# A change to a kernel

A Trainium2 kernel in Tile. Each change is traced through the code before it is run; then its result is given, and at the end why.

## The inputs

From the reference program:

~~~python
D_MODEL = 1024
BATCH = 1
SEQ = 1024
DEPTH = 1
DEC_BATCH = 8
DEC_SEQ = 16
PAST_LEN = 256
CHUNK = 64
WINDOW = 128
WINDOW_CHUNKS = WINDOW // CHUNK
HEAD_DIM = 64
N_HEADS = 16
N_KV_HEADS = 4
Q_PER_KV = N_HEADS // N_KV_HEADS
D_ATTN = N_HEADS * HEAD_DIM
D_KV = N_KV_HEADS * HEAD_DIM
SCALE = HEAD_DIM ** -0.5
SSM_HEADS = 16
SSM_HEAD_DIM = 64
SSM_GROUPS = 4
HEADS_PER_GROUP = SSM_HEADS // SSM_GROUPS
SSM_STATE = 128
D_SSM = SSM_HEADS * SSM_HEAD_DIM
CONV_WIDTH = 4
CONV_DIM = D_SSM + 2 * SSM_GROUPS * SSM_STATE
D_MIX = D_ATTN + D_SSM
IN_SPLITS = (D_ATTN, D_ATTN + D_KV, D_ATTN + 2 * D_KV, D_ATTN + 2 * D_KV + D_SSM,
             D_ATTN + 2 * D_KV + D_SSM + CONV_DIM)
D_IN = D_ATTN + 2 * D_KV + D_SSM + CONV_DIM + SSM_HEADS
D_FF = -(-8 * D_MODEL // (3 * 256)) * 256
EPS = 1e-6
kernel_name = 'hymba_swa_sink_ssd_stream_step'
_first_inputs = setup_inputs
_narrow_inputs = setup_inputs
~~~

The reference program's inputs, by name, type and shape:

~~~text
x_prompt: float32 [1, 1024, 1024]
x_sample: float32 [8, 16, 1024]
cache_k: float32 [1, 8, 128, 4, 64]
cache_v: float32 [1, 8, 128, 4, 64]
state_conv: float32 [1, 8, 3, 2048]
state_ssm: float32 [1, 8, 16, 64, 128]
ln1_g: float32 [1, 1024]
w_in: float32 [1, 1024, 4624]
conv_w: float32 [1, 4, 2048]
conv_b: float32 [1, 2048]
dt_bias: float32 [1, 16]
a_log: float32 [1, 16]
d_skip: float32 [1, 16]
ssm_norm_w: float32 [1, 1024]
sinks: float32 [1, 16]
w_out: float32 [1, 2048, 1024]
ln2_g: float32 [1, 1024]
w_gate: float32 [1, 1024, 2816]
w_up: float32 [1, 1024, 2816]
w_down: float32 [1, 2816, 1024]
final_g: float32 [1024]
~~~

## The kernel

This version passes the check below. Parts that the changes do not touch are left out, as marked.

~~~python
from contextlib import ExitStack
import numpy as np
import concourse.bass as bass
from concourse import mybir
F32 = mybir.dt.float32
F32R = mybir.dt.float32r
AF = mybir.ActivationFunctionType
ALU = mybir.AluOpType
AX = mybir.AxisListType
PSUM = bass.MemoryType.PSUM
EPS = 1e-6
NEG = -1.0e30
T = 1152
NK = 8
NFF = 22
NB = 384
# ... lines 17 to 25 stand in the diff
    return ap.to_broadcast(list(shape))
def width(ap):
    return int(np.prod(ap.shape[1:]))
class Task:
    def __init__(self, gen, prio, at):
        self.gen, self.prio, self.ends, self.at = gen, prio, {}, at
        self.engine, self.bufs, self.after, self.loose = None, None, None, False
# ... lines 33 to 39 stand in the diff
        self.sched, self.key, self.real, self.cost = sched, key, real, cost
    def __getattr__(self, name):
        f = getattr(self.real, name)
        def call(*a, **k):
            args = [x.tensor.name for x in list(a) + list(k.values()) if hasattr(x, "tensor")]
            out = k.get("out", a[0] if a else None).tensor.name
            self.sched.charge(self.key, self.cost(name, a, k), args, out)
# ... lines 47 to 55 left out
def gpsimd_cost(name, a, k):
    out = k.get("out", a[0] if a else None)
    n = width(out)
    if k.get("op") == ALU.pow:
        return 0.3 + 0.165 * n
    return {"tensor_copy": 0.1 + 3.5e-3 * n, "tensor_scalar": 0.155 + 0.84e-3 * n, "memset": 0.1 + 0.5e-3 * n}.get(
        name, 0.15 + 2.1e-3 * n)
class Sched:
# ... lines 64 to 77 stand in the diff
        self.cur = was
    def end(self):
        return max(list(self.cur.ends.values()) + [self.cur.at])
    def charge(self, e, cost, args=(), out=None):
        c = self.cur
        start = max([self.free[e], c.ready(e)] + [self.wrote.get((e, x), 0.0) for x in args])
        if out is not None:
            self.wrote[e, out] = start + cost + LAG
        self.free[e] = c.ends[e] = start + cost
    def release(self, name, n=1, after=0.0):
        self.slots[name] += [self.end() + after] * n
    def advance(self, t):
        try:
            want = next(t.gen)
        except StopIteration:
            self.tasks.remove(t)
            return
        want = want if isinstance(want, tuple) else (want,)
        t.engine, t.bufs, t.after, t.loose = (want + (None, None, False)[len(want) - 1:])
    def estimate(self, t):
# ... lines 98 to 102 left out
        for k, n in (t.bufs or {}).items():
# ... lines 104 to 106 left out
            early = max(early, sorted(s)[n - 1])
        best = None
        for e, cost in (t.engine if isinstance(t.engine, dict) else {t.engine: 0.0}).items():
            est = max(early, self.free[e], 0.0 if t.loose else t.ready(e))
            if best is None or est + cost < best[0]:
                best = (est + cost, est, e)
        return best[1], best[2], early
    def issue(self):
        while self.tasks:
            best = None
            for t in self.tasks:
                e = self.estimate(t)
                if e is not None:
                    key = (e[0], t.prio)
                    if best is None or key < best[0]:
                        best = (key, t, e)
            if best is None:
                raise RuntimeError("no task can go on")
            _, t, (est, e, early) = best
            for k, n in (t.bufs or {}).items():
                s = self.slots[k]
                s.sort()
                del s[:n]
            if t.loose:
                t.ends, t.at = {}, 0.0
            t.at = max(t.at, est if e == "x" else early)
            t.engine = e
            self.cur = t
            self.advance(t)
            self.cur = None
class Kernel(Sched):
    def __init__(self, tc, io):
        super().__init__()
        self.tc, self.nc, self.io = tc, tc.nc, io
        self.done = {}
# ... lines 142 to 146 left out
    def scalar_cost(self, name, a, k):
        n = width(k.get("in_", a[1] if len(a) > 1 else None))
        func, t = k.get("func"), 0.0
        if func in (AF.Exp, AF.Silu) and func != self.table:
            self.table, t = func, 1.3
        src = k["in_"] if "in_" in k else a[1]
        return t + (0.05 if src.tensor.name.startswith(("mm", "mx")) else 0.095) + n * 0.83e-3 + 0.095 * (("accum_out" in k) + any(hasattr(k.get(x), "tensor") for x in ("bias", "scale")))
    def dma(self, out, in_, nbytes=None):
        n = nbytes or int(np.prod(out.shape)) * 4
# ... lines 156 to 167 stand in the diff
        self.mm(out, l(0), r(1), False, False)
        self.mm(out, l(1), r(0), False, stop)
    def set(self, key):
        self.done[key] = self.end()
    def after(self, *keys):
        def f():
            ts = [self.done.get(k) for k in keys]
            return None if None in ts else max(ts) + HOP
        return f
    def tile(self, pool, shape, tag, dt=F32, full=None, bufs=None):
        return pool.tile(list(shape), dt, tag=tag, name=tag, padded_shape=None if full is None else list(full),
                         bufs=bufs)
    def bank(self, kind="mx"):
        return (self.psd if kind == "mm" else self.psm).tile([128, 512], F32, tag=kind, name=kind)
    def weight_order(self):
        io, order = self.io, []
# ... lines 184 to 198 left out
    def weights(self):
        self.wt, self.wnext = {}, 0
        self.done["ws", -1] = 0.0
        for i, (ap, kind) in enumerate(self.weight_order()):
            yield "d", dict(raw=1), self.after(("xs",)) if i == 1 else None, True
            n = 1088 if kind == "z0" else 1024
            raw = self.tile(self.rawp, [128, n], "raw", full=[128, 1088])
            self.dma(raw, ap)
            self.spawn(self.split_w(i, raw, n), self.cur.prio)
    def split_w(self, i, raw, n):
# ... lines 209 to 217 left out
        h, at = n // 2, self.end() + HOP
        for c in (slice(0, h), slice(h, None)):
# ... lines 220 to 222 left out
            end = max(self.end(), 0.0 if c.start == 0 else end)
        self.cur.at = end
# ... lines 225 to 231 left out
    def copy(self, out, in_, bufs=None, after=None):
# ... lines 233 to 245 left out
        ps = self.bank()
# ... lines 247 to 259 left out
        ds = [self.tile(self.np, [128, 128], "diag", bufs=3) for _ in range(3)]
# ... lines 261 to 263 left out
        ps = self.bank()
# ... lines 265 to 270 left out
    def add(self, x, y, after=None):
        n = width(x)
        yield {"g": 0.15 + 2.1e-3 * n, "v": PAR["av"] + 1.04e-3 * n}, None, after
        (self.g if self.cur.engine == "g" else self.v).tensor_tensor(out=x, in0=x, in1=y, op=ALU.add)
    def norm1(self, b, xs=None):
        n, t, total = NB, BLOCKS[b]["t0"], []
        for k in range(NK):
# ... lines 278 to 283 left out
            if (k % 4 if b == 0 else k) == 0:
                yield "s", None, None if xs is None else self.after(("x0", k))
                total.append(self.tile(self.np, [128, n], "total", bufs=2))
# ... lines 287 to 289 left out
                sq = self.tile(self.xp, [128, n], "sq", bufs=BUFS["sq"])
# ... lines 291 to 318 left out
            v = self.tile(self.xp, [128, n], "sq", bufs=BUFS["sq"])
# ... lines 320 to 330 left out
            v = self.tile(self.xp, [128, n], "sq", bufs=BUFS["sq"])
# ... lines 332 to 347 left out
        pack = cp.tile([128, CONSTS["end"]], F32, name="pack")
# ... lines 349 to 369 left out
        ps = self.bank(kind)
# ... lines 371 to 377 left out
    def evac(self, b, out, ps, o, **kw):
        n = width(out)
        src, r = ps[:, o:o + n], self.rs[:, o:o + n]
        if kw:
            src, r = src.rearrange("p (c t) -> p c t", **kw), r.rearrange("p (c t) -> p c t", **kw)
        if b == 0:
            yield "v", None, self.after(("norm1", 0))
            self.v.tensor_tensor(out=out, in0=src, in1=r, op=ALU.mult)
        else:
            yield from self.copy(out, src)
    def attn_set(self, b, P, last):
        blk = BLOCKS[b]
        n, samp, npr = NB, blk["samp"], blk["npr"]
# ... lines 391 to 396 left out
        key, kind = ("P", b, P), "mx" if b == P == 0 else "mm"
        units = npr // 64 + 2 * samp
        self.left[key] = units + 1
        def post_q(r):
            def f(ps):
                yield from self.evac(b, qt[:, 0:npr // 64, r], ps, 0, t=64)
                if samp:
                    yield "v", None, self.cur.at
                    self.v.tensor_copy(qs[:, :, r], ps[:, npr:n].rearrange("p (b t) -> p b t", b=8))
                self.release(kind)
# ... lines 407 to 434 left out
    def unit_done(self, key, what):
        self.left[key] -= 1
        if not self.left[key]:
            self.release(what)
            self.set(key)
# ... lines 440 to 444 left out
        ps = self.bank()
# ... lines 446 to 456 left out
    def softmax(self, nb, scores, neg, sink, p, banks):
        v, s = self.v, self.s
        yield "v"
        nsm, nm, den, es = (self.tile(self.sp, [128, nb], f"{x}{nb}", bufs=4) for x in ("nsm", "nm", "den", "es"))
        for ps, lo, cnt in scores:
# ... lines 462 to 466 left out
        for ps, lo, cnt in scores:
            for j in range(cnt):
                s.activation(out=p[i], in_=ps[:, j], func=AF.Exp, bias=nm[:, i:i + 1], scale=0.125,
                             accum_out=den[:, i:i + 1])
# ... lines 471 to 477 left out
    def attn_unit(self, b, P, cl, qt, kt, vv, key):
# ... lines 479 to 482 left out
        ks = 128 + 64 * cl - 64 * (nk - 1)
# ... lines 484 to 497 left out
        segs, k = [], 0
# ... lines 499 to 503 left out
        parts, pts = [], []
        yield "t", dict(mx=2, pt=2)
        for h in range(2):
            ps = self.bank()
            pt = self.tile(self.ap, [128, 512], "pt", bufs=BUFS["pt"])
# ... lines 509 to 514 left out
        for i, (k0, w, vt_i, p0) in enumerate(segs):
            o = i * 256
            for h, (ps, pt) in enumerate(pts):
                yield from self.copy(pt[p0:p0 + w, o:o + 256], ps[0:w, o:o + 256])
                parts.append((h, i, vv[p0:p0 + w, vt_i, 64 * h:64 * h + 64], pt[p0:p0 + w, o:o + 256]))
# ... lines 520 to 527 stand in the diff
        yield from self.split(m[:, 0], m[:, 1], po[:, 0:256])
        self.release("mx")
        self.unit_done(key, "qkv")
        yield "d"
        self.dma(self.mixa[P][:, pos * 512:(pos + 1) * 512].bitcast(F32), m.rearrange("p a c -> p (a c)").bitcast(F32))
        self.release("mo")
        self.set(("mixa", P, pos))
    def attn_sample(self, P, half, qs, kt, vt, key):
        yield "t", dict(mx=2, pt=1, po=1), self.after(key + ("vt",))
        po, ps = self.bank(), self.bank()
        vn = self.tile(self.ap, [16, 4, 128], "pt", full=[128, 4, 128], bufs=BUFS["pt"])
# ... lines 539 to 546 left out
    def attn_stream(self, P, half, j, qs, kt, vn, po, key):
        io, v, s = self.io, self.v, self.s
        bt, made = 4 * half + j, self.end()
        yield "d", dict(kv=1), None, True
        ks = self.tile(self.ap, [128, 144], "ks", bufs=BUFS["kv"])
        self.dma(ks[:, 0:128], io["cache_k"][P][:, bt])
        cv = self.tile(self.ap, [128, 128], "cv", bufs=BUFS["kv"])
        self.dma(cv, io["cache_v"][P][:, bt])
        yield "v"
        v.tensor_copy(ks[:, 128:144], kt[:, 384 + 16 * bt:400 + 16 * bt])
        yield "t", dict(mx=1, p=1), max(made, self.after(key + ("k",))())
        ps = self.bank()
# ... lines 559 to 565 stand in the diff
        yield "t", dict(mx=1, pt=1)
        ps = self.bank()
        self.tr(ps[:, 0:128], p[:, 0:128])
        self.tr(ps[0:16, 128:256], p[:, 128:144])
        self.release("p")
        pt = self.tile(self.ap, [128, 256], "pt", full=[128, 512], bufs=BUFS["pt"])
        yield from self.copy(pt[:, 0:128], ps[:, 0:128])
# ... lines 573 to 582 stand in the diff
        if self.left[key + (half,)]:
            return
        self.release("pt")
        yield "s", dict(mo=1)
        m = self.tile(self.ap, [128, 2, 4, 64], "mo", F32R, bufs=BUFS["mo"])
# ... lines 588 to 596 left out
        self.release("mo")
        self.set(("mixa", P, pos))
    def ssm_set(self, b, g, last):
        blk = BLOCKS[b]
        n, nt, samp, npr = NB, 3, blk["samp"], blk["npr"]
# ... lines 602 to 644 stand in the diff
            dtr = self.tile(self.dp, [128, nt, 16], "dtr")
        def post_z(tl, ps):
            zs = act[:, zo + tl * 256:zo + tl * 256 + 256]
            yield "s", None, self.after(("norm1", 0))
            if b == 0:
                s.activation(out=zs, in_=ps[:, 0:256], func=AF.Copy, scale=self.rtok[:, 2 * tl:2 * tl + 1])
# ... lines 651 to 662 left out
        for tl in range(nt):
# ... lines 664 to 666 left out
            for k in range(NK):
                if k % 2 == 0:
                    yield "t"
                self.mm3(ps[:, 0:zw], lambda s: us[k][:, s, tl * 128:(tl + 1) * 128], lambda s: wz[k // 4][:, s, k % 4],
                         k == 0, k == NK - 1)
# ... lines 672 to 697 stand in the diff
        yield "v", None, after
        self.v.tensor_scalar(out=out, in0=tap(0), scalar1=wv[:, 0:1], scalar2=self.convb[:, ct:ct + 1],
                             op0=ALU.mult, op1=ALU.add)
        for i in range(1, 4):
            yield "v"
            self.v.scalar_tensor_tensor(out=out, in0=tap(i), scalar=wv[:, i:i + 1], in1=out, op0=ALU.mult, op1=ALU.add)
    def make_dt(self, b, x):
        blk, dp, v, s = BLOCKS[b], self.dp, self.v, self.s
# ... lines 706 to 712 stand in the diff
        yield "s"
        s.activation(out=e, in_=e, func=AF.Exp)
        yield "v"
        v.tensor_scalar(out=r, in0=e, scalar1=2.0, scalar2=None, op0=ALU.add)
        v.reciprocal(out=r, in_=r)
        v.tensor_tensor(out=r, in0=r, in1=e, op=ALU.mult)
# ... lines 719 to 726 left out
        da, ncs, ecs, dec, dtd = new("da"), new("ncs"), new("ecs"), new("dec"), new("dtd")
# ... lines 728 to 734 left out
        for ps, lp, ls in ((cs, self.tri, self.btri), (mid, self.mid, self.btri), (suf, self.suf, self.bsuf),
                           (tot, self.ones, None)):
# ... lines 737 to 740 left out
        csb = new("csb")
# ... lines 742 to 752 left out
        pt = self.bank()
        self.tr(pt[0:w, 0:128], f(csb))
        ct = self.tile(dp, [128, 128], "ct", bufs=1)
# ... lines 756 to 762 left out
        if samp:
# ... lines 764 to 768 left out
            pd = self.bank()
            self.mm(pd[:, 0:128], self.ones, dm.rearrange("p h b -> p (h b)"))
            yield "s"
            sdec = self.tile(dp, [128, 16, 8], "sdec", bufs=1)
            s.activation(out=sdec.rearrange("p h b -> p (h b)"), in_=pd[:, 0:128], func=AF.Exp)
            self.release("mx")
# ... lines 775 to 781 stand in the diff
        first = b == 0 and tl == 0
# ... lines 783 to 803 stand in the diff
            self.tr(px[:, j * 128:(j + 1) * 128], col(j))
        xv = px[:, 0:256].rearrange("p (h c) -> p h c", h=4)
        xd, xe, y = (self.tile(self.gp, [128, 4, 64], x, bufs=2) for x in ("xd", "xe", "y"))
        bt = self.tile(self.gp, [128, 128], "bt", bufs=2)
        tp = self.end() + HOP
# ... lines 809 to 821 stand in the diff
        v.tensor_tensor(out=y, in0=xv, in1=bc(self.rows16[:, 32 + 4 * g:36 + 4 * g, None], [128, 4, 64]), op=ALU.mult)
        self.release("mx")
        if samp:
            bes = []
            for e in range(2):
# ... lines 827 to 843 stand in the diff
                self.mm(py[:, 256:512], col(3), self.h[g])
            yield "t", dict(mx=1)
            ph = self.bank()
            self.mm(ph[:, 0:256], bt, xe.rearrange("p h c -> p (h c)"))
            self.spawn(self.next_state(b, g, tl, ph, hs, d, num), self.cur.prio)
        tp = self.end()
        if not first:
            yield "v"
            yo = self.tile(self.gp, [128, 4, 64], "yo", bufs=2)
            v.tensor_tensor(out=yo, in0=py[:, 256:512].rearrange("p (h c) -> p h c", h=4),
                            in1=bc(d["ecs"][:, tl, hs, None], [128, 4, 64]), op=ALU.mult)
            v.tensor_tensor(out=y, in0=y, in1=yo, op=ALU.add)
        yield "v"
        yf = y.rearrange("p h c -> p (h c)")
# ... lines 858 to 867 stand in the diff
        self.g.tensor_tensor(out=ss, in0=ss, in1=self.mhalf[:, 0:1], op=ALU.pow)
        yield "v"
        v.scalar_tensor_tensor(out=yf, in0=yf, scalar=ss, in1=nw, op0=ALU.mult, op1=ALU.mult)
        yield "t", dict(mx=1)
        pt = self.bank()
        for j in range(2):
            self.tr(pt[:, j * 128:(j + 1) * 128], yf[:, j * 128:(j + 1) * 128])
        yield "s", dict(ms=1)
        m = self.tile(self.gp, [128, 2, 2, 2, 64], "ms", F32R, bufs=2)
# ... lines 877 to 885 stand in the diff
                 m.rearrange("p a s j c -> p (a s j c)").bitcast(F32))
# ... lines 887 to 897 stand in the diff
        yield "v"
        if b == 0 and tl == 0:
            v.tensor_copy(hn, ph[:, 0:256])
        else:
            v.tensor_tensor(out=hn.rearrange("p (h c) -> p h c", h=4), in0=hn.rearrange("p (h c) -> p h c", h=4),
                            in1=bc(d["dec"][:, tl, hs, None], [128, 4, 64]), op=ALU.mult)
            v.tensor_tensor(out=hn, in0=hn, in1=ph[:, 0:256], op=ALU.add)
        self.release("mx")
        self.set(("h", g, num))
# ... lines 907 to 924 stand in the diff
            for i in range(4):
                keys = ([("mixa", i, c) for c in range(c0, c0 + nch)] if i < 2
                        else [("mixs", 2 * i - 4 + g, c) for c in range(3 * b, 3 * b + 3) for g in range(2)])
                yield "d", dict(mix=1), self.after(*keys), True
                t = pool.tile([128, 3072], F32R, tag="mix", name="mix", bufs=BUFS["mix"])
# ... lines 930 to 962 left out
            x = self.tile(self.x3p, [128, NB], "x3", bufs=BUFS["x3"])
# ... lines 964 to 979 left out
    def sq_add(self, key, total, x, ct):
# ... lines 981 to 983 left out
        else:
            yield "s", dict(sg=1)
            sq = self.tile(self.yp, [128, NB], "sg", bufs=BUFS["sg"])
# ... lines 987 to 996 left out
            v = self.tile(self.yp, [128, NB], "un2", bufs=BUFS["un2"])
# ... lines 998 to 1010 left out
        self.hs[f] = h
# ... lines 1012 to 1024 left out
    def swish(self, f, b, h, pg, pu):
        n, t = NB, b * NB
        yield "s", dict(sg=1)
        sg = self.tile(self.yp, [128, n], "sg", bufs=BUFS["sg"])
# ... lines 1029 to 1035 left out
    def down(self, f0):
        n = NB
        iw = [self.w(), self.w()]
        last = f0 == NFF - 2
# ... lines 1040 to 1065 left out
        for ct in range(NK):
# ... lines 1067 to 1074 left out
    def stream(self):
        for b in range(3):
            for i, (kind, j) in enumerate(SETS):
                last = i == len(SETS) - 1
# ... lines 1079 to 1085 left out
        c, cm = self.late, ExitStack()
# ... lines 1087 to 1107 left out
    def close_mixers(self):
        keys = [("G", b, i) for b in range(3) for k, i in SETS if k == "G"]
# ... lines 1110 to 1120 left out
    def opened(self, stack, name, bufs=1, **kw):
        return stack.enter_context(self.tc.tile_pool(name=name, bufs=bufs, reuse_waits="tile", **kw))
    def run(self):
        tc, nc = self.tc, self.nc
        self.engines()
        self.left, self.us, self.dts, self.mix, self.u2, self.hs = {}, [[], [], []], {}, {}, {}, {}
        base, self.mixers, self.proj, self.late = (ExitStack() for _ in range(4))
        with base:
# ... lines 1129 to 1131 left out
            self.csd = [dr.tile([48, 128], F32, name=f"csd{b}") for b in range(3)]
# ... lines 1133 to 1143 left out
            self.kc = [cp.tile([128, 128], F32, name=f"kc{i}") for i in range(2)]
            self.vc = [cp.tile([128, 128], F32, name=f"vc{i}") for i in range(2)]
            self.hp, self.dp, self.gp = self.opened(m, "ssmp"), self.opened(m, "dp", 2), self.opened(m, "gp")
# ... lines 1147 to 1153 stand in the diff
                self.spawn(self.first_rows(), 1, 0.0)
                self.spawn(self.stream(), 1 << 30, 0.0)
                self.issue()
# ... lines 1157 to 1163 stand in the diff
def layout_in(inp):
    f = lambda a: np.ascontiguousarray(a)
    A = {k: np.asarray(v) for k, v in inp.items()}
    d = {}
    x = np.concatenate([A["x_prompt"][0, :640], A["x_sample"].reshape(128, 1024), A["x_prompt"][0, 640:]], axis=0)
# ... lines 1169 to 1177 left out
    cc = kp(w[:, 4096:4608]).reshape(8, 128, 4, 128).transpose(2, 1, 0, 3).reshape(4, 1, 128, 1024)
# ... lines 1179 to 1195 left out
    le = i[:, None] <= i[None, :]
    same = i[:, None] // 16 == i[None, :] // 16
    d["tri"] = le.astype(np.float32)
    d["btri"] = (le & same).astype(np.float32)
    m = 63
    d["mid"] = ((le & (i[:, None] > m)).astype(np.float32)
                - (~le & (i[:, None] <= m)).astype(np.float32))
    d["suf"] = (~le).astype(np.float32)
    d["bsuf"] = (~le & same).astype(np.float32)
    d["negm"] = np.where(le, 0.0, NEG).astype(np.float32)
    d["nbm"] = np.where(le & same, 0.0, NEG).astype(np.float32)
    par = (i[:, None] // 16 % 2 == np.arange(2)[None, :]).astype(np.float32)
    bm = (i[:, None] // 16 == np.arange(8)[None, :]).astype(np.float32)
    d["parity"] = f(np.concatenate([par, bm], axis=1))
    gain = lambda a: a.reshape(8, 128).T
    d["gains"] = f(np.concatenate([gain(A["ln1_g"][0]), gain(A["ln2_g"][0]), gain(A["final_g"])], axis=1))
    def chan(a):
# ... lines 1213 to 1216 left out
        return np.concatenate([xs, bs, cs], axis=-2).reshape(*lead, 16, 128)
    d["convw"] = f(chan(A["conv_w"][0]).transpose(2, 1, 0).reshape(128, 64))
    d["convb"] = f(chan(A["conv_b"][0]).T)
# ... lines 1220 to 1226 stand in the diff
    d["sink_s"] = f(np.broadcast_to(s, (8, 16, 2)).reshape(128, 2))
    r = np.concatenate([A["dt_bias"][0], A["a_log"][0], A["d_skip"][0]])
    d["rows16"] = f(np.broadcast_to(r, (128, 48)))
    d["gains"] = f(d["gains"])
    d["consts"] = f(np.concatenate([d.pop(k) for k in list(CONSTS)[:-1]], axis=1))
    d["normw"] = f(np.broadcast_to(A["ssm_norm_w"][0], (128, 1024)))
# ... lines 1233 to 1235 left out
def layout_out(o):
# ... lines 1237 to 1239 left out
    def kv(a):
        t = a.transpose(2, 0, 1).reshape(256, 4, 64)
        return f(t[:128].reshape(1, 1, 128, 4, 64)), f(t[128:].reshape(1, 8, 16, 4, 64))
    kp, ks = kv(o["k_out"])
    vp, vs = kv(o["v_out"])
    c = o["conv_out"].reshape(128, 4, 4, 9, 3).transpose(3, 4, 1, 2, 0)
# ... lines 1246 to 1252 stand in the diff
    import concourse.tile as tile
    from concourse.bass_utils import run_bass_kernel_spmd
    arrays = layout_in(inputs)
    nc = bacc.Bacc("TRN2", target_bir_lowering=False, num_devices=1)
    io = {n: nc.dram_tensor(n, a.shape, mybir.dt.from_np(a.dtype), kind="ExternalInput").ap()
          for n, a in arrays.items()}
    for n, s in OUTS.items():
        io[n] = nc.dram_tensor(n, s, F32, kind="ExternalOutput").ap()
# ... lines 1261 to 1264 left out
~~~

## The check

Each version is built for the chip and then run in the instruction-level simulator with its race detector on. The run must end, and the outputs must be finite and agree with the reference within bounds. A version can fail by a data race, a semaphore race, a deadlock, NaN or inf, wrong values, a read of memory that it has not written, or a refusal by the build. The simulator fills memory that was never written with NaN and refuses most reads of bytes that still belong to an earlier tile. Tile gives a tile its slot at its first write; tiles of one tag take their slots in the order in which the code first writes them, while other ready work may be reordered; a deadlock over slots is found when the kernel is built.

## Change 1, to the kernel above

~~~diff
--- before.py
+++ after.py
@@ -17,9 +17,10 @@
 BLOCKS = (dict(t0=0, npr=384, c0=0, samp=False, tile=0), dict(t0=384, npr=256, c0=6, samp=True, tile=3),
           dict(t0=768, npr=384, c0=10, samp=False, tile=5))
 SETS = (("P", 0), ("G", 0), ("G", 1), ("P", 1), ("G", 2), ("G", 3))
-BUFS = dict(mm=2, mx=6, raw=2, w=3, u=10, qkv=2, act=2, pre=1, p=3, pt=6, mo=2, ms=2, ssm=2, kv=3, h0=3, hn=2,
-            x=2, sq=4, diag=3, x3=2, un2=2, sg=2, h=3, nw=2, po=2, mix=2)
-PAR = dict(wprio=0, hs=0.1, hv=2.0, lv=2.0, cv=0.07, av=0.07)
+PAIRS = [0, 2, 4, 6, 1, 3, 5, 7]
+BUFS = dict(mm=2, mx=6, raw=2, w=3, u=10, qkv=2, act=2, pre=4, st=1, p=3, pt=6, mo=2, ms=2, ssm=2, row=2, kv=3, h0=4,
+            x=2, sq=4, diag=3, x3=2, un2=2, sg=2, h=3, nw=3, po=2, mix=2)
+PAR = dict(wprio=0, conv=0, rv=1.0, hs=0.1, hv=2.0, lv=2.0, cv=0.07, av=0.07)
 HOP = 0.2
 LAG = 0.13
 def bc(ap, shape):
@@ -33,7 +34,8 @@
     def ready(self, engine):
         t = self.at
         for e, x in self.ends.items():
-            t = max(t, x if e == engine else x + HOP)
+            if not e == engine == "d":
+                t = max(t, x if e == engine else x + HOP)
         return t
 class Engine:
     def __init__(self, sched, key, real, cost):
@@ -64,14 +66,14 @@
     def __init__(self):
         self.free = dict(t=0.0, v=0.0, s=0.0, g=0.0, d=0.0, x=0.0)
         self.tasks, self.cur, self.seq, self.table = [], None, 0, None
-        self.wrote = {}
+        self.wrote, self.cols = {}, set()
         self.slots = {k: [0.0] * n for k, n in BUFS.items()}
     def spawn(self, gen, prio=None, at=None):
         if at is None:
             at = self.end() + HOP if self.cur else 0.0
         self.seq += 1
         t = Task(gen, self.seq if prio is None else prio, at)
-        t.made = at
+        t.made, t.seq = at, self.seq
         self.tasks.append(t)
         was, self.cur = self.cur, t
         self.advance(t)
@@ -156,12 +158,20 @@
         self.charge("d", 0.03 + n / 360e3 if n < 300000 else n / 360e3)
         self.cur.ends["d"] += 1.8
         self.nc.sync.dma_start(out=out, in_=in_)
-    def mm(self, out, l, r, start=True, stop=True):
+    def mm(self, out, l, r, start=True, stop=True, col=None):
         m, n = width(l), width(r)
-        self.charge("t", max(m, n) / 600 + 0.005 if l.dtype == F32 else max(m / 1200, n / 2400) + 0.0025)
+        cost = max(m, n) / 600 + 0.005 if l.dtype == F32 else max(m / 1200, n / 2400) + 0.0025
+        if col is None or col in self.cols or self.free["t"] < self.cur.ready("t"):
+            self.cols = set()
+        elif self.cols:
+            cost = m / 1200
+        if col is not None:
+            self.cols.add(col)
+        self.charge("t", cost)
         self.nc.tensor.matmul(out, l, r, start=start, stop=stop)
     def tr(self, out, x):
         self.charge("t", x.shape[0] / 1200)
+        self.cols = set()
         self.nc.tensor.transpose(out, x, self.ident[0:x.shape[0], 0:x.shape[0]])
     def mm3(self, out, l, r, start, stop):
         self.mm(out, l(0), r(0), start, False)
@@ -520,8 +530,8 @@
         self.release("mx", 2)
         yield "t", dict(mx=1), self.after(key + ("v",))
         po = self.bank()
-        for h, i, l, r in sorted(parts, key=lambda x: x[:2]):
-            self.mm(po[64 * h:64 * h + 64, 0:256], l, r, i == 0, i == len(segs) - 1)
+        for h, i, l, r in sorted(parts, key=lambda x: (x[1], x[0])):
+            self.mm(po[64 * h:64 * h + 64, 0:256], l, r, i == 0, i == len(segs) - 1, col=h)
         self.release("pt", 2)
         yield "s", dict(mo=1)
         m = self.tile(self.ap, [128, 2, 256], "mo", F32R, bufs=BUFS["mo"])
@@ -559,7 +569,7 @@
         p = self.tile(self.ap, [128, 144], "p", full=[128, 768], bufs=BUFS["p"])
         for h in range(2):
             self.mm(ps[64 * h:64 * h + 64, 0:144], qs[64 * h:64 * h + 64, bt].rearrange("p r t -> p (r t)"),
-                    ks[64 * h:64 * h + 64])
+                    ks[64 * h:64 * h + 64], col=h)
         rinv = yield from self.softmax(1, [(ps[:, 0:144].rearrange("p (a w) -> p a w", a=1), 0, 1)],
                                        self.neg_s[:, P:P + 1], self.sink_s[:, P:P + 1], [p], 1)
         v.tensor_scalar(out=p, in0=p, scalar1=rinv, scalar2=None, op0=ALU.mult)
@@ -573,10 +583,11 @@
         yield from self.copy(pt[0:16, 128:256], ps[0:16, 128:256])
         self.release("mx")
         yield "t"
+        o = [po[64 * h:64 * h + 64, 64 * j:64 * j + 64] for h in range(2)]
         for h in range(2):
-            o = po[64 * h:64 * h + 64, 64 * j:64 * j + 64]
-            self.mm(o, cv[:, 64 * h:64 * h + 64], pt[:, 64 * h:64 * h + 64], True, False)
-            self.mm(o, vn[:, j, 64 * h:64 * h + 64], pt[0:16, 128 + 64 * h:192 + 64 * h], False, True)
+            self.mm(o[h], cv[:, 64 * h:64 * h + 64], pt[:, 64 * h:64 * h + 64], True, False, col=h)
+        for h in range(2):
+            self.mm(o[h], vn[:, j, 64 * h:64 * h + 64], pt[0:16, 128 + 64 * h:192 + 64 * h], False, True, col=h)
         self.release("pt")
         self.release("kv")
         self.left[key + (half,)] -= 1
@@ -602,43 +613,60 @@
         v, s = self.v, self.s
         key = ("G", b, g)
         self.left[key] = nt
+        self.left[key + ("st",)] = 4
         yield "t", dict(act=1, nw=1)
         act = self.tile(self.gp, [128, 4 * n + nt * 256], "act", bufs=BUFS["act"])
         nw = self.tile(self.gp, [128, 256], "nw", bufs=BUFS["nw"])
         zo = 4 * n
-        pre = prs = None
+        pres, st = [], None
+        def begin():
+            nonlocal st
+            yield "d", None, None, True
+            self.dma(nw, self.io["normw"][:, 256 * g:256 * g + 256])
+            if samp:
+                yield "d", dict(st=1), None, True
+                st = self.tile(self.gp, [128, 4, 8, 3], "st", bufs=1)
+                self.dma(st, self.io["state_conv"][:, 4 * g:4 * g + 4])
+            self.set(key + ("begun",))
         def post(j):
             def f(ps):
-                yield from self.evac(b, pre[:, j, 3:3 + npr], ps, 0)
+                pre, prs = pres[j]
+                yield from self.evac(b, pre[:, 3:3 + npr], ps, 0)
                 if samp:
                     yield "v", None, self.cur.at
-                    v.tensor_copy(prs[:, j, :, 3:19], ps[:, npr:n].rearrange("p (b t) -> p b t", b=8))
+                    v.tensor_copy(prs[:, :, 3:19], ps[:, npr:n].rearrange("p (b t) -> p b t", b=8))
                 self.release("mm")
-                self.spawn(conv(j))
+                self.spawn(conv(j, pre, prs), PAR["conv"] or None)
                 if j == 3:
                     self.spawn(finish())
             return f
-        def conv(j):
+        def conv(j, pre, prs):
             ct = 4 * g + j
-            yield from self.conv(act[:, j * n:j * n + npr], lambda i: pre[:, j, i:i + npr], ct,
-                                 self.after(key + ("begun",)))
+            yield "v", None, self.after(key + ("begun",)) if samp else None
+            if b == 0:
+                v.memset(pre[:, 0:3], 0.0)
+            else:
+                v.tensor_copy(pre[:, 0:3], self.cc[:, ct])
+            yield from self.conv(act[:, j * n:j * n + npr], lambda i: pre[:, i:i + npr], ct)
+            v.tensor_copy((self.co if b == 2 else self.cc)[:, ct, 0:3], pre[:, npr:npr + 3])
             if samp:
+                v.tensor_copy(prs[:, :, 0:3], st[:, j])
                 yield from self.conv(act[:, j * n + npr:j * n + n].rearrange("p (b t) -> p b t", b=8),
-                                     lambda i: prs[:, j, :, i:i + 16], ct)
+                                     lambda i: prs[:, :, i:i + 16], ct)
+                v.tensor_copy(self.co[:, ct, 3:27].rearrange("p (b i) -> p b i", b=8), prs[:, :, 16:19])
+                self.unit_done(key + ("st",), "st")
+            self.release("pre")
             self.set(key + ("conv", j))
         def finish():
-            yield "v", None, self.after(*[key + ("conv", j) for j in range(4)])
-            if samp:
-                for j in range(4):
-                    v.tensor_copy(self.co[:, 4 * g + j, 3:27].rearrange("p (b i) -> p b i", b=8), prs[:, j, :, 16:19])
-            v.tensor_copy(self.co[:, 4 * g:4 * g + 4, 0:3] if b == 2 else self.cc[:, 4 * g:4 * g + 4],
-                          pre[:, :, npr:npr + 3])
-            self.release("pre")
-            yield "s", None, self.after(*[key + ("z", tl) for tl in range(nt)])
+            yield "s", None, self.after(*[key + ("conv", j) for j in range(4)], *[key + ("z", tl) for tl in range(nt)])
             s.activation(out=act, in_=act, func=AF.Silu)
             self.set(key + ("act",))
             for tl in range(nt):
-                self.spawn(self.ssm_unit(b, g, tl, act, n, zo, nw, key))
+                self.spawn(self.ssm_unit(b, g, tl, act, n, zo, nw, key, rows))
+        self.spawn(begin(), 1, self.end())
+        rows = [[] for _ in range(nt)]
+        for tl in range(nt):
+            self.spawn(self.decays(b, g, tl, rows[tl], key))
         iz = [self.w(), self.w()]
         zw = 272 if g == 0 else 256
         if g == 0:
@@ -672,26 +700,10 @@
                 if tl == nt - 1 and k % 4 == 3:
                     self.release("w")
             self.spawn(post_z(tl, ps), 0)
-        yield "t", dict(pre=1)
-        pre = self.tile(self.gp, [128, 4, 3 + npr + (152 if samp else 0)], "pre", full=[128, 4, 411], bufs=1)
-        prs = pre[:, :, 3 + npr:].rearrange("p j (b i) -> p j b i", b=8) if samp else None
-        def begin():
-            yield "d"
-            self.dma(nw, self.io["normw"][:, 256 * g:256 * g + 256])
-            if samp:
-                yield "d", None, self.cur.at
-                st = self.tile(self.gp, [128, 4, 8, 3], "st", bufs=1)
-                self.dma(st, self.io["state_conv"][:, 4 * g:4 * g + 4])
-                yield "g"
-                self.g.tensor_copy(prs[:, :, :, 0:3], st)
-            yield "v", None, self.cur.at
-            if b == 0:
-                v.memset(pre[:, :, 0:3], 0.0)
-            else:
-                v.tensor_copy(pre[:, :, 0:3], self.cc[:, 4 * g:4 * g + 4])
-            self.set(key + ("begun",))
-        self.spawn(begin(), 1, self.end())
         for j in range(4):
+            yield "t", dict(pre=1)
+            pre = self.tile(self.gp, [128, 3 + npr + (152 if samp else 0)], "pre", full=[128, 411], bufs=BUFS["pre"])
+            pres.append((pre, pre[:, 3 + npr:].rearrange("p (b i) -> p b i", b=8) if samp else None))
             yield from self.dense(b, post(j), last and j == 3)
     def conv(self, out, tap, ct, after=None):
         wv = self.convw[:, 4 * ct:4 * ct + 4]
@@ -706,7 +718,7 @@
         nt, samp = 3, blk["samp"]
         sh = [128, nt, 16]
         def new(nm):
-            return dp.tile(sh, F32, tag=nm, name=nm)
+            return self.tile(dp, sh, nm, bufs=1 if nm in ("e", "s", "q", "da", "csb") else 2)
         e, r, q, dt = new("e"), new("s"), new("q"), new("dt")
         yield "v"
         v.scalar_tensor_tensor(out=e, in0=x, scalar=-1.0, in1=x, op0=ALU.mult, op1=ALU.min)
@@ -775,7 +787,21 @@
             d["sdec"] = sdec
         self.dts[b] = d
         self.set(("dt", b))
-    def ssm_unit(self, b, g, tl, act, n, zo, nw, key):
+    def decays(self, b, g, tl, row, key):
+        yield "d", dict(row=1), self.after(("csd", b))
+        r = self.tile(self.gp, [128, 4, 128], "row", bufs=BUFS["row"])
+        row.append(r)
+        self.dma(r, self.csd[b][tl * 16 + 4 * g:tl * 16 + 4 * g + 4].partition_broadcast(128), 512 * 512)
+        yield {"g": 1.23, "v": 0.6 + PAR["rv"]}, None, self.after(("dt", b))
+        m = self.nbm if BLOCKS[b]["samp"] and tl == 2 else self.negm
+        (self.g if self.cur.engine == "g" else self.v).tensor_tensor(
+            out=r, in0=r, in1=bc(m[:, None, :], [128, 4, 128]), op=ALU.add)
+        yield "s"
+        ncs = self.dts[b]["ncs"]
+        for h in range(4):
+            self.s.activation(out=r[:, h], in_=r[:, h], func=AF.Exp, bias=ncs[:, tl, 4 * g + h:4 * g + h + 1])
+        self.set(key + ("row", tl))
+    def ssm_unit(self, b, g, tl, act, n, zo, nw, key, rows):
         v, s, io = self.v, self.s, self.io
         blk = BLOCKS[b]
         samp = blk["samp"] and tl == 2
@@ -783,21 +809,12 @@
         num = blk["tile"] + tl
         hs = slice(4 * g, 4 * g + 4)
         col = lambda j: act[:, j * n + tl * 128:j * n + tl * 128 + 128]
-        yield "d", dict(ssm=1), self.after(("csd", b), key + ("act",))
+        row = rows[tl]
+        yield "t", dict(mx=1, ssm=1), self.after(key + ("act",))
+        d = self.dts[b]
         if samp:
             h0s = []
             self.spawn(self.load_h0(g, h0s), self.cur.prio)
-        row = self.tile(self.gp, [128, 4, 128], "row", bufs=2)
-        self.dma(row, self.csd[b][tl * 16 + 4 * g:tl * 16 + 4 * g + 4].partition_broadcast(128), 512 * 512)
-        yield "g", None, self.after(("dt", b))
-        d = self.dts[b]
-        self.g.tensor_tensor(out=row, in0=row, in1=bc((self.nbm if samp else self.negm)[:, None, :], [128, 4, 128]),
-                             op=ALU.add)
-        yield "s"
-        for h in range(4):
-            s.activation(out=row[:, h], in_=row[:, h], func=AF.Exp, bias=d["ncs"][:, tl, 4 * g + h:4 * g + h + 1])
-        at = self.end() + HOP
-        yield "t", dict(mx=1), self.cur.at
         px = self.bank()
         self.mm(px[:, 384:512], col(2), col(3))
         for j in range(3):
@@ -809,13 +826,15 @@
         yield "s", None, tp
         s.copy(bt, px[:, 256:384])
         yield "v", None, tp
-        v.tensor_tensor(out=row, in0=row, in1=bc(px[:, None, 384:512], [128, 4, 128]), op=ALU.mult)
+        yield "v", None, self.after(key + ("row", tl))
+        v.tensor_tensor(out=row[0], in0=row[0], in1=bc(px[:, None, 384:512], [128, 4, 128]), op=ALU.mult)
         v.tensor_tensor(out=xd, in0=xv, in1=bc(d["dt"][:, tl, hs, None], [128, 4, 64]), op=ALU.mult)
         at = self.end() + HOP
         yield "t", dict(mx=1), at
         py = self.bank()
         for h in range(4):
-            self.mm(py[:, 64 * h:64 * h + 64], row[:, h], xd[:, h])
+            self.mm(py[:, 64 * h:64 * h + 64], row[0][:, h], xd[:, h])
+        self.release("row")
         tp = self.end()
         yield "v", None, at
         v.tensor_tensor(out=xe, in0=xv, in1=bc(d["dtd"][:, tl, hs, None], [128, 4, 64]), op=ALU.mult)
@@ -827,17 +846,21 @@
                 be = self.tile(self.gp, [128, 128], "be", bufs=2)
                 v.tensor_scalar(out=be, in0=bt, scalar1=self.parity[:, e:e + 1], scalar2=None, op0=ALU.mult)
                 bes.append(be)
-            for q in range(8):
-                yield "v", None, self.after(("h0", g, q))
-                h0, cm = h0s[q], self.cm[q % 2]
-                c0 = 3 * n + tl * 128 + 16 * q
-                v.tensor_copy(cm[:, 112:128], act[:, c0:c0 + 16])
-                yield "t", dict(mx=1, hn=1)
-                self.mm(py[:, 256:512], cm[:, 112 - 16 * q:240 - 16 * q], h0, q == 0, q == 7)
-                ph = self.bank()
-                p0 = 32 * (q // 2)
-                self.mm(ph[:, 0:256], bes[q % 2][p0:p0 + 32], xe[p0:p0 + 32].rearrange("p h c -> p (h c)"))
-                self.spawn(self.sample_state(g, q, h0, ph, hs, d), self.cur.prio)
+            cc = act[:, 3 * n + tl * 128:3 * n + tl * 128 + 128].rearrange("p (j e t) -> p j e t", e=2, t=16)
+            for e in range(2):
+                v.tensor_copy(self.cm[e][:, :, e], cc[:, :, e])
+            for e in range(2):
+                yield "t", None, self.after(("h0", g, 2 * e), ("h0", g, 2 * e + 1))
+                for j in range(4):
+                    self.mm(py[32 * j:32 * j + 32, 256:512], self.cm[e][:, j].rearrange("p e t -> p (e t)"),
+                            h0s[2 * e + j // 2][:, j % 2], e == 0, e == 1, col=j)
+                for i in range(2):
+                    yield "t", dict(mx=2)
+                    ph = [self.bank() for _ in range(2)]
+                    for p, j in zip(ph, (2 * i, 2 * i + 1)):
+                        self.mm(p[:, 0:256], bes[e][32 * j:32 * j + 32],
+                                xe[32 * j:32 * j + 32].rearrange("p h c -> p (h c)"))
+                    self.spawn(self.sample_state(g, 2 * e + i, h0s[2 * e + i], ph, hs, d), self.cur.prio)
         else:
             yield "t", None, None if first else self.after(("h", g, num - 1))
             if not first:
@@ -858,10 +881,11 @@
         v.tensor_tensor(out=yf, in0=py[:, 0:256], in1=yf, op=ALU.add)
         self.release("mx")
         v.tensor_tensor(out=yf, in0=yf, in1=act[:, zo + tl * 256:zo + tl * 256 + 256], op=ALU.mult)
+        self.unit_done(key, "act")
         yield "s"
         ss = self.tile(self.sp, [128, 1], "ss", bufs=4)
-        sq = self.tile(self.gp, [128, 256], "sqg", bufs=1)
-        s.activation(out=sq, in_=yf, func=AF.Square, accum_out=ss)
+        sq = self.tile(self.gp, [128, 4, 64], "yo", bufs=2)
+        s.activation(out=sq.rearrange("p h c -> p (h c)"), in_=yf, func=AF.Square, accum_out=ss)
         yield "v"
         v.tensor_scalar(out=ss, in0=ss, scalar1=1.0 / 256, scalar2=EPS, op0=ALU.mult, op1=ALU.add)
         yield "g"
@@ -877,9 +901,9 @@
         yield from self.split(m[:, :, 0], m[:, :, 1], pt[:, 0:256].rearrange("p (j a c) -> p a j c", j=2, a=2))
         self.release("mx")
         self.release("ssm")
-        if self.left[key] == 1:
+        self.left[key + ("nw",)] = self.left.get(key + ("nw",), 3) - 1
+        if not self.left[key + ("nw",)]:
             self.release("nw")
-        self.unit_done(key, "act")
         c = blk["t0"] // 64 + 2 * tl
         yield "d"
         self.dma(self.mixs[g][:, c * 256:(c + 2) * 256].bitcast(F32),
@@ -887,11 +911,11 @@
         self.release("ms")
         self.set(("mixs", g, 3 * b + tl))
     def load_h0(self, g, h0s):
-        for q in range(8):
+        for i in range(4):
             yield "d", dict(h0=1), None, True
-            h0s.append(self.tile(self.gp, [128, 256], "h0", bufs=BUFS["h0"]))
-            self.dma(h0s[-1], self.io["state_ssm"][g][:, q])
-            self.set(("h0", g, q))
+            h0s.append(self.tile(self.gp, [128, 2, 256], "h0", bufs=BUFS["h0"]))
+            self.dma(h0s[-1], self.io["state_ssm"][g][:, 2 * i:2 * i + 2])
+            self.set(("h0", g, i))
     def next_state(self, b, g, tl, ph, hs, d, num):
         v = self.v
         hn = self.h[g]
@@ -907,18 +931,20 @@
         if b == 2 and tl == 2:
             yield "d"
             self.dma(self.io["ssmp"][g], hn)
-    def sample_state(self, g, q, h0, ph, hs, d):
+    def sample_state(self, g, i, h0, ph, hs, d):
         v = self.v
-        yield "v"
-        hn = self.tile(self.gp, [128, 256], "hn", bufs=BUFS["hn"])
-        v.tensor_tensor(out=hn.rearrange("p (h c) -> p h c", h=4), in0=h0.rearrange("p (h c) -> p h c", h=4),
-                        in1=bc(d["sdec"][:, hs, q:q + 1], [128, 4, 64]), op=ALU.mult)
+        q = 4 * (i % 2) + i // 2
+        dec = d["sdec"][:, hs, q:q + 3:2].rearrange("p h q -> p q h")
+        hv = h0.rearrange("p q (h c) -> p q h c", h=4)
+        yield "v"
+        for j in range(2):
+            v.tensor_tensor(out=hv[:, j], in0=hv[:, j], in1=bc(dec[:, j, :, None], [128, 4, 64]), op=ALU.mult)
+        for j in range(2):
+            v.tensor_tensor(out=h0[:, j], in0=h0[:, j], in1=ph[j][:, 0:256], op=ALU.add)
+        self.release("mx", 2)
+        yield "d"
+        self.dma(self.io["ssms"][g][:, 512 * i:512 * i + 512], h0.rearrange("p q c -> p (q c)"))
         self.release("h0")
-        v.tensor_tensor(out=hn, in0=hn, in1=ph[:, 0:256], op=ALU.add)
-        self.release("mx")
-        yield "d"
-        self.dma(self.io["ssms"][g][:, q * 256:(q + 1) * 256], hn)
-        self.release("hn")
     def load_mix(self, pool):
         for b in range(3):
             c0, nch = BLOCKS[b]["t0"] // 64, NB // 64
@@ -1147,7 +1173,7 @@
             self.h = [self.hp.tile([128, 256], F32, name=f"h{g}") for g in range(4)]
             self.cc = self.hp.tile([128, 16, 3], F32, name="cc")
             self.co = self.hp.tile([128, 16, 27], F32, name="co")
-            self.cm = [self.hp.tile([128, 240], F32, name=f"cm{i}") for i in range(2)]
+            self.cm = [self.hp.tile([128, 4, 2, 16], F32, name=f"cm{i}") for i in range(2)]
             with tc.manual_schedule():
                 for t in self.cm:
                     nc.gpsimd.memset(t, 0.0)
@@ -1157,7 +1183,7 @@
             self.late.close()
 CONSTS, _n = {}, 0
 for _k, _w in (("ident", 128), ("ones", 128), ("tri", 128), ("btri", 128), ("mid", 128), ("suf", 128), ("bsuf", 128),
-               ("negm", 128), ("nbm", 128), ("convw", 64), ("convb", 16), ("sink_p", 8), ("sink_s", 2),
+               ("negm", 128), ("nbm", 128),               ("convw", 64), ("convb", 16), ("sink_p", 8), ("sink_s", 2),
                ("rows16", 48), ("parity", 10), ("end", 0)):
     CONSTS[_k] = _n
     _n += _w
@@ -1220,7 +1246,7 @@
     d["state_conv"] = f(chan(A["state_conv"][0]).transpose(3, 2, 0, 1))
     d["cache_k"] = f(A["cache_k"][0].reshape(8, 128, 2, 128).transpose(2, 3, 0, 1))
     d["cache_v"] = f(A["cache_v"][0].reshape(8, 128, 2, 128).transpose(2, 1, 0, 3))
-    d["state_ssm"] = f(A["state_ssm"][0].reshape(8, 4, 256, 128).transpose(1, 3, 0, 2))
+    d["state_ssm"] = f(A["state_ssm"][0].reshape(8, 4, 256, 128).transpose(1, 3, 0, 2)[:, :, PAIRS])
     s = A["sinks"][0].reshape(2, 2, 2, 2).transpose(3, 0, 1, 2).reshape(2, 1, 8)
     d["sink_p"] = f(np.broadcast_to(s, (2, 64, 8)).reshape(128, 8))
     s = A["sinks"][0].reshape(2, 8).T.reshape(8, 1, 2)
@@ -1246,7 +1272,7 @@
     c = np.concatenate([c[..., 0:2, :].reshape(9, 3, 1024), c[..., 2, :].reshape(9, 3, 512),
                         c[..., 3, :].reshape(9, 3, 512)], axis=-1)
     sp = o["ssmp"].reshape(4, 128, 4, 64).transpose(0, 2, 3, 1).reshape(1, 1, 16, 64, 128)
-    ss = o["ssms"].reshape(4, 128, 8, 4, 64).transpose(2, 0, 3, 4, 1).reshape(1, 8, 16, 64, 128)
+    ss = o["ssms"].reshape(4, 128, 8, 4, 64)[:, :, np.argsort(PAIRS)].transpose(2, 0, 3, 4, 1).reshape(1, 8, 16, 64, 128)
     return (yp, ys, kp, vp, f(c[0].reshape(1, 1, 3, 2048)), f(sp), ks, vs, f(c[1:].reshape(1, 8, 3, 2048)), f(ss))
 def kernel(**inputs):
     import concourse.bacc as bacc
~~~

### Trace

**Step 1. Hunks in order.**
- Constants: `pre` 1 to 4, new `st`=1 and `row`=2, `h0` 4, `hn` gone, `nw` 3, `PAIRS`.
- `Task.ready`, `charge` inputs and `mm(col=)`: the cost model only.
- `attn_unit`: order of the `po` matmuls, now by segment then head.
- `attn_stream`: the two heads' groups in `po` are interleaved.
- `ssm_set`: `begin`, `st`, one `pre` per channel tile, the `cc`/`co` copies inside `conv`, `decays` spawned early.
- `make_dt`: five tags fall to one buffer.
- `decays` is new. `ssm_unit` loses its row code, has `cm` as [128,4,2,16], `ph` in pairs, `act` released earlier, and `sqg` replaced by tag `yo`.
- `load_h0`, `sample_state`: pairs of states, updated in place.
- Host: `PAIRS` order of `state_ssm`, `argsort` for `ssms`.

**Step 2. Interleaved groups in `po`.** Does a second `start` wipe an open group? Head 0 writes partitions 0-63 and head 1 writes 64-127. The Trainium skill's PSUM page states that the clear covers one bank times the quadrants written, so quadrants 0-1 and 2-3 are independent. With two segments the order is (0,h0) start, (0,h1) start, (1,h0), (1,h1), and each head accumulates only in its own quadrants. In `attn_stream` the groups for column block j open and close with no `yield` between the four matmuls. A later j clears bits, but earlier blocks are finished and data stays. As for row tiles: the old order put consecutive segments of one head into the same quadrants, while the new one puts a different head between them. No new pairing on one quadrant comes closer.

**Step 3. State permutation.** Position 4e+j of `PAIRS` holds 2j+e: e=0 gives 0,2,4,6 and e=1 gives 1,3,5,7. The operand `h0s[2 * e + j // 2][:, j % 2]` is position 4e+j, hence sequence 2j+e. `cm[e][:, j]` has tokens 32j+16e to 32j+16e+15 in half e and zeros in the other half, from the initial memset. Output `py[32 * j:32 * j + 32]` covers sequences 2j and 2j+1. At e=0 the second half receives zeros, and at e=1 it is added. First trip j=0: sequence 0. Last trip e=1, j=3: sequence 7. All agree. The starts 0/32/64/96 are legal column tiles, M=32.

**Step 4. Updating states.** For e, i the unit passes index 2e+i and banks for j=2i, 2i+1. In `sample_state`, `q = 4 * (i % 2) + i // 2`: index 0 gives 0 (0,2), index 1 gives 4 (4,6), index 2 gives 1 (1,3), index 3 gives 5 (5,7, slice 5:8:2). These equal 2j+e. `bes[e]` masks the wrong parity inside each 32-row block. Output columns `512 * i` keep pair order, and `[:, :, np.argsort(PAIRS)]` undoes it. The in-place multiply of `h0` is emitted after both `py` reads of that e, since the task is spawned afterwards, and Tile orders the write after the reads. Each add has one PSUM input. The two matmuls of a pair use different row tiles, but each has its own bank.

**Step 5. `cm` and `be` across groups.** Can group 1's sample unit overwrite `cm` before group 0's second-e matmuls are emitted? The copies precede two `yield "t"` loops, and `ssm`=2 admits two units. Group 1 must first finish its own z and four dense passes and its Silu, at roughly 8·3·0.163 µs = 3.9 µs per dense pass. The wait inside group 0 is for four 256 KiB loads and bank pairs. An overlap is improbable, although no key forbids it.

**Step 6. `pre`, `st`, convolution.** `pre` is 3+256+152 = 411 or 387 wide, inside `full=[128, 411]`. Columns 0:3 come from memset or `cc`, and 3 onward from `evac`. `prs` 0:3 comes from `st[:, j]` and 3:19 from the PSUM copy. The sampled `conv` waits on `begun`, so `st` is bound and loaded. Its count starts at 4 and each of four tiles lowers it, after which slot `st` returns. `cc[:, ct]` for block b+1 is read after block b wrote it, because `act`=2 forces earlier sets to finish. `release("pre")` follows the last read. `nw` is written by `begin` long before a unit reads it, and is released by its own count of three.

**Step 7. Rows and slots.** Three `decays` tasks share two slots. The first two take rows, and the third gets the one released after `py`. Does the next group steal it? Both wait on the same `("csd", b)`, estimates tie, and the key `(e[0], t.prio)` favours the lower sequence number. Units also queue in this order for `ssm`. `row[0]` is read after `key + ("row", tl)`, so the list is filled. `d = self.dts[b]` no longer waits for `("dt", b)`. A missing entry would be a KeyError, but `act` comes after four dense passes and a Silu, while `make_dt` starts from z. The spawning lines are left out.

**Step 8. Banks.** A sample unit holds `py` and asks for two. Two such units and two `po` holders make four of six, and two remain. Other holders release before asking again on the printed lines.

**Step 9. Space.** `h0` four of 2048 B replaces 6144 B for `h0`+`hn`: +2048. `nw` +1024, `sqg` −1024, `cm` −896, five `dp` tags of 192 B −960. `pre` is equal at 6576 before its slots are padded. Net about +200 B.

**Step 10. Earlier `unit_done`.** `act` has its last read one line above, so the slot is safe. The same call sets `("G", b, i)`, which `close_mixers` collects, while `yo` and `ms` from `gp` are still to be written. The old order also had a read of `m` after this key, so the close needs something besides it. Its remaining lines are left out and cannot be judged.

**Step 11. `make_dt` buffers.** The tags `e`, `s`, `q`, `da`, `csb` are scratch of one call per block. The tensors from `new` that are read after `make_dt` (`dt`, `ncs`, `ecs`, `dec`, `dtd`) keep two.

**Step 12. Weighing.** Nothing printed gives a certain fault. Remaining doubts are the close of the mixers, the unguarded `dts[b]` and reuse of `cm`. The riskiest new access is the in-place `h0` update. It closes with `self.spawn(self.sample_state(...))`, which follows the `py` matmuls. The forecast is a pass.

Verdict before the run: it passes the check (chance of passing: 71 in 100).

### Result

The version passed the check.

## Why change 1 passed

A near version produced NaN or inf:

~~~text
NonfiniteError: dt.float32@row_1032_set:[[512, 128], [1, 128]]_acted has 3930 nonfinite elements, 23.98681640625%
~~~

From that version to this one (the hunks that bear on the fault; 8 others are left out):

~~~diff
--- before.py
+++ after.py
@@ -10,4 +10,5 @@
 PSUM = bass.MemoryType.PSUM
 EPS = 1e-6
+NEG = -1.0e30
 T = 1152
 NK = 8
@@ -814,5 +793,9 @@
         row.append(r)
         self.dma(r, self.csd[b][tl * 16 + 4 * g:tl * 16 + 4 * g + 4].partition_broadcast(128), 512 * 512)
-        yield "s", None, self.after(("dt", b))
+        yield {"g": 1.23, "v": 0.6 + PAR["rv"]}, None, self.after(("dt", b))
+        m = self.nbm if BLOCKS[b]["samp"] and tl == 2 else self.negm
+        (self.g if self.cur.engine == "g" else self.v).tensor_tensor(
+            out=r, in0=r, in1=bc(m[:, None, :], [128, 4, 128]), op=ALU.add)
+        yield "s"
         ncs = self.dts[b]["ncs"]
         for h in range(4):
@@ -844,9 +827,6 @@
         s.copy(bt, px[:, 256:384])
         yield "v", None, tp
-        cb = self.tile(self.gp, [128, 128], "cb", bufs=2)
-        v.tensor_tensor(out=cb, in0=px[:, 384:512], in1=self.btri if samp else self.tri, op=ALU.mult)
         yield "v", None, self.after(key + ("row", tl))
-        v.scalar_tensor_tensor(out=row[0], in0=row[0], scalar=1.0, in1=bc(cb[:, None], [128, 4, 128]), op0=ALU.min,
-                               op1=ALU.mult)
+        v.tensor_tensor(out=row[0], in0=row[0], in1=bc(px[:, None, 384:512], [128, 4, 128]), op=ALU.mult)
         v.tensor_tensor(out=xd, in0=xv, in1=bc(d["dt"][:, tl, hs, None], [128, 4, 64]), op=ALU.mult)
         at = self.end() + HOP
@@ -1204,5 +1184,5 @@
 CONSTS, _n = {}, 0
 for _k, _w in (("ident", 128), ("ones", 128), ("tri", 128), ("btri", 128), ("mid", 128), ("suf", 128), ("bsuf", 128),
-               ("convw", 64), ("convb", 16), ("sink_p", 8), ("sink_s", 2),
+               ("negm", 128), ("nbm", 128),               ("convw", 64), ("convb", 16), ("sink_p", 8), ("sink_s", 2),
                ("rows16", 48), ("parity", 10), ("end", 0)):
     CONSTS[_k] = _n
@@ -1249,4 +1229,6 @@
     d["suf"] = (~le).astype(np.float32)
     d["bsuf"] = (~le & same).astype(np.float32)
+    d["negm"] = np.where(le, 0.0, NEG).astype(np.float32)
+    d["nbm"] = np.where(le & same, 0.0, NEG).astype(np.float32)
     par = (i[:, None] // 16 % 2 == np.arange(2)[None, :]).astype(np.float32)
     bm = (i[:, None] // 16 == np.arange(8)[None, :]).astype(np.float32)
~~~

The easiest place to break was the decay `Exp`, now in `decays`. `bias=ncs` turns each row into a difference of cumulative decays. It is meant only where `le` holds (for samples, `le & same`). Elsewhere the difference likely has the other sign and can exceed fp32 after `Exp`.

The line that prevents this is `out=r, in0=r, in1=bc(m[:, None, :], [128, 4, 128]), op=ALU.add`, with `negm`/`nbm` holding `NEG` at -1.0e30. It runs before `Exp`, so masked entries become 0. The check also rejects nonfinite values on the way, by its own list.

The near version had no `NEG`, and its `decays` went from the DMA straight to `Exp`. It clamped later, with `scalar=1.0` and `ALU.min`, then multiplied by a triangular `cb`. The message names a `row` tile just written by the activation, pattern 128 by 128: one head. 3930 of 16384 elements is 23.99%, fewer than the 8128 that `le` excludes. So the fault sits at `Exp`, ahead of the clamp. Whether that clamp would have given finite outputs is not run.

The kernel before change 1 had the same protection, as a Pool add of `negm`/`nbm` inside `ssm_unit`. The deciding rules come from the code and the message.

On a chip. No chip run of this version is shown, and a pass in the simulator leaves that open.

The trace in hindsight. The forecast was right, but no step tests the mask before `Exp`; step 7 follows row slots and keys only. Steps 3 and 4 hold on the printed lines.

Step 9 is false: "replaces 6144 B for `h0`+`hn`: +2048". The old buffers were 3 and 2 of 1024 B, 5120 B, so growth is 3072 B. Its net "about +200 B" becomes 1216 B before slot padding.

Step 1 is false in "the cost model only": `ready` feeds `estimate`, by which `issue` picks the emission order.

Step 6's "long before a unit reads it" for `nw` has no key in unsampled blocks. Step 7's tie is a guess. Step 6's "forces earlier sets to finish" is too strong: two `act` slots bound how many sets are open, not which, and no printed key orders `cc` across blocks. Step 8 is false in "Other holders release before asking again on the printed lines": `ssm_unit` asks for `py` while it still holds `px`, and an unsampled unit asks for `ph` while it holds `py`. Steps 10 and 11 lean on left-out lines. The run settles, for the simulator, the `dts[b]`, `cm` and mixer-close doubts.

To carry over. When an `Exp` over a causal decay matrix is moved, check that the mask still enters its input beforehand: under a check that rejects inf on the way, a later clamp is too late.
